# A change to a kernel

A Trainium2 kernel in raw Bass. Each change is traced through the code before it is run; then its result is given, and at the end why.

## The inputs

From the reference program:

~~~python
D_MODEL = 1024
BATCH = 1
SEQ = 256
DEPTH = 1
CHUNK = 64
Q_BLOCK = 128
RWKV_WIDTH = D_MODEL // 2
RWKV_HEAD = 64
RWKV_HEADS = RWKV_WIDTH // RWKV_HEAD
DECAY_LORA = 64
AAA_LORA = 64
GATE_LORA = 128
DIFF_WIDTH = D_MODEL - RWKV_WIDTH
DIFF_HEAD = 64
DIFF_HEADS = DIFF_WIDTH // (2 * DIFF_HEAD)
MEM_LEN = 256
XATTN_HEADS = 4
XATTN_HEAD = D_MODEL // XATTN_HEADS
N_EXPERTS = 32
TOP_K = 4
D_FF = D_MODEL
SWIGLU_LIMIT = 7.0
SWIGLU_ALPHA = 1.702
MOE_BLOCK = 256
NORM_EPS = 1e-5
GN_EPS = 64e-5
RWKV_COL_SIZES = (RWKV_WIDTH, RWKV_WIDTH, RWKV_WIDTH, DECAY_LORA, AAA_LORA, GATE_LORA)
SHIFT_COLS = sum(RWKV_COL_SIZES)
IN_COLS = SHIFT_COLS + 3 * DIFF_WIDTH
kernel_name = "hybrid_rwkv7_diffattn_moe_block"
_drawn_inputs = setup_inputs
def setup_inputs(seed: int = 0) -> dict:
    key = jax.random.key(seed)
    ks = iter(jax.random.split(key, 40))
    L, D, E, F = DEPTH, D_MODEL, N_EXPERTS, D_FF
    nrm = lambda shape, s: jax.random.normal(next(ks), shape, jnp.float32) * s
    ratio = jnp.linspace(0.0, 1.0, RWKV_WIDTH, dtype=jnp.float32)
    return {
        "x": nrm((BATCH, SEQ, D), 1.0),
        "mem": nrm((BATCH, MEM_LEN, D), 1.0),
        "norm1_g": 1.0 + nrm((L, D), 0.02),
        "w_in": nrm((L, D, IN_COLS), D ** -0.5),
        "mu_shift": jax.random.uniform(next(ks), (L, SHIFT_COLS), jnp.float32),
        "w0": (-6.5 + 5.0 * ratio ** 0.9)[None, :] + nrm((L, RWKV_WIDTH), 0.1),
        "w2": nrm((L, DECAY_LORA, RWKV_WIDTH), 0.1 * DECAY_LORA ** -0.5),
        "a0": nrm((L, RWKV_WIDTH), 0.1),
        "a2": nrm((L, AAA_LORA, RWKV_WIDTH), AAA_LORA ** -0.5),
        "g2": nrm((L, GATE_LORA, RWKV_WIDTH), GATE_LORA ** -0.5),
        "k_k": 0.85 + nrm((L, RWKV_WIDTH), 0.02),
        "k_a": 1.0 + nrm((L, RWKV_WIDTH), 0.02),
        "r_k": nrm((L, RWKV_HEADS, RWKV_HEAD), 0.1),
        "lnx_g": 1.0 + nrm((L, RWKV_WIDTH), 0.02),
        "lnx_b": nrm((L, RWKV_WIDTH), 0.02),
        "lam_q1": nrm((L, DIFF_HEAD), 0.1),
        "lam_k1": nrm((L, DIFF_HEAD), 0.1),
        "lam_q2": nrm((L, DIFF_HEAD), 0.1),
        "lam_k2": nrm((L, DIFF_HEAD), 0.1),
        "subln_g": 1.0 + nrm((L, 2 * DIFF_HEAD), 0.02),
        "w_out": nrm((L, D, D), D ** -0.5),
        "norm2_g": 1.0 + nrm((L, D), 0.02),
        "mem_norm_g": 1.0 + nrm((L, D), 0.02),
        "wq_x": nrm((L, D, D), D ** -0.5),
        "wkv_x": nrm((L, D, 2 * D), D ** -0.5),
        "wo_x": nrm((L, D, D), D ** -0.5),
        "norm3_g": 1.0 + nrm((L, D), 0.02),
        "router_w": nrm((L, D, E), D ** -0.5),
        "router_b": nrm((L, E), 0.01),
        "moe_w1": nrm((L, E, D, 2 * F), D ** -0.5),
        "moe_b1": nrm((L, E, 2 * F), 0.01),
        "moe_w2": nrm((L, E, F, D), F ** -0.5),
        "moe_b2": nrm((L, E, D), 0.01),
        "final_g": 1.0 + nrm((D,), 0.02),
    }
def setup_inputs(seed=0):
    import zlib
    import numpy as np
    out = dict(_drawn_inputs(seed))
    spreads = {}
    factors = {'w2': 4.234,
     'k_k': 4.781,
     'k_a': 2.906,
     'lnx_g': 2.67,
     'norm2_g': 5.141,
     'mem_norm_g': 4.244,
     'moe_b1': 38.543,
     'moe_b2': 44.625,
     'final_g': 8.089,
     'norm3_g': 3.971,
     'router_b': 8.0}
    for name, (base, spread) in spreads.items():
        noise = np.random.default_rng([zlib.crc32(name.encode()), seed]).standard_normal(out[name].shape)
        drawn = base * np.exp(spread * noise) if base else spread * noise
        out[name] = __import__('jax').numpy.asarray(drawn.astype(out[name].dtype))
    for name, factor in factors.items():
        out[name] = (out[name] * factor).astype(out[name].dtype)
    return out
~~~

## The kernel

This version passes the check below. Parts that the changes do not touch are left out, as marked.

~~~python
import itertools
from contextlib import ExitStack
import concourse.bass as bass
from concourse import mybir
F32 = mybir.dt.float32
I32 = mybir.dt.int32
U32 = mybir.dt.uint32
ALU = mybir.AluOpType
ACT = mybir.ActivationFunctionType
AX = mybir.AxisListType
P = 128
T = 256
NT = T // P
D = 1024
KC = D // P
# ... lines 16 to 18 left out
HD = 64
# ... lines 20 to 22 left out
E = 32
# ... lines 24 to 28 left out
EPS = 1e-5
GN_EPS = 64e-5
LAMBDA_INIT = 0.8 - 0.6
XSCALE = (D // XH) ** -0.5
# ... lines 33 to 38 left out
SLOTS = 5
PER = 3
UNITS_ALL = PER * E
TURN = 5
SPLIT = (5, 7)
WCOL = 256
BLK = 64
# ... lines 46 to 60 left out
def program(nc, a, out):
    with ExitStack() as ctx:
        def sb(name, shape, dt=F32):
            return ctx.enter_context(nc.sbuf_tensor(name, shape, dt))
        sems = {}
        def sem(name):
            if name not in sems:
                sems[name] = ctx.enter_context(nc.semaphore(name))
            return sems[name]
# ... lines 70 to 72 left out
        ps = ctx.enter_context(nc.psum_tensor("ps", [P, 8, 512], F32))
        def cut(at, *shape):
            n = 1
            for s in shape:
                n *= s
            assert at + n <= NF
            v = arena[:, at:at + n]
            if len(shape) == 2:
                v = v.rearrange("p (a b) -> p a b", a=shape[0])
            if len(shape) == 3:
                v = v.rearrange("p (a b c) -> p a b c", a=shape[0], b=shape[1])
            if len(shape) == 4:
                v = v.rearrange("p (a b c d) -> p a b c d", a=shape[0], b=shape[1], c=shape[2])
            return v
# ... lines 87 to 99 left out
        H0, XT0, E0, P0, AR0, BT0, KT0, BK0, GT0, QD0 = 0, 2048, 4096, 11264, 14848, 16896, 17920, 18944, 20992, 22016
# ... lines 101 to 158 left out
        xe, xeT, gg, sg, ll, yy = (cut(M0 + 512 * n, 512) for n in range(6))
        ac, acT = sg, gg
        sel = cut(M0 + 3072, NT, BLK)
        selg = cut(M0 + 3200, NT, P)
        GT = cut(M0 + 3456, T)
# ... lines 164 to 167 left out
        fing = cut(M0 + 4480, D)
        flat = lambda v: v.rearrange("p a b -> p (a b)")
        units = [flat(ring[:, 4 * u:4 * u + 4, :]) for u in range(3)] + [cut(XT0, UNIT), cut(BT0, UNIT)]
        ident = sb("ident", [P, P])
        masks = sb("masks", [P, 4, P])
# ... lines 173 to 188 left out
        st = sb("st", [P, 64])
# ... lines 190 to 203 left out
        def chunk(label, bank=None):
# ... lines 205 to 247 left out
        for nm in ("z2", "z3"):
# ... lines 249 to 306 left out
        def begin(pe, name):
# ... lines 308 to 310 left out
            return ps[:, b, :]
        def done(ins, name):
            ins.then_inc(filled[where[name][0]], 1)
        def product(eng, name):
            b, k = where[name]
            eng.wait_ge(filled[b], k)
            return ps[:, b, :]
        def drain(ins, name):
            ins.then_inc(drained[where[name][0]], 1)
        def taken(eng, name):
            b, k = where[name]
            eng.wait_ge(drained[b], k)
        landed = [sem(f"slot{s}_landed") for s in range(PRE)]
        unit_landed = [sem(f"unit{u}_landed") for u in range(SLOTS)]
        uses = [len(range(u, UNITS_ALL, SLOTS)) for u in range(SLOTS)]
        eused = sem("expert_units_used")
# ... lines 327 to 330 left out
        def rows_dma(eng, rows):
            for name, n in rows:
# ... lines 333 to 337 left out
        def _(sp):
            for i in range(NT):
                sp.dma_start(h[:, i, :], a["x"][0, i * P:(i + 1) * P, :]).then_inc(sem(f"x{i}_in"), 16)
            rows_dma(sp, ROWS[7:])
            w1v, w2v = a["moe_w1"], a["moe_w2"]
            H = UNIT // 2
            def unit(n, half=None):
                e, t = n // PER, n % PER
                src, dst = (w1v[e, t] if t < 2 else w2v[e]), units[n % SLOTS]
                return (dst, src) if half is None else (dst[:, half * H:(half + 1) * H], src[:, half * H:(half + 1) * H])
            def load(n, half=None):
                sp.dma_start(*unit(n, half)).then_inc(unit_landed[n % SLOTS], 16)
            def released(n, half=1):
                e, t = n // PER, n % PER
                if t == 0:
                    sp.wait_ge(eused, 3 * e + half + 1)
                elif half == 0:
                    sp.wait_ge(eused, 3 * e + t + 1)
                else:
                    sp.wait_ge(sem("hid_filled" if t == 1 else "yy_filled"), e + 1)
            early = [1, 4]
            for n, (w, c0) in enumerate(PRE_CHUNKS.values()):
                if n >= PRE:
                    product(sp, ORDER[n - PRE])
                sp.dma_start(ring[:, n % PRE, :].rearrange("p (k n) -> p k n", k=KC),
                             mats[w][:, c0:c0 + WCOL].rearrange("(k p) n -> p k n", p=P)).then_inc(landed[n % PRE], 16)
                if n == 1:
                    sp.dma_start(memN[:, :, :], a["mem"][0].rearrange("(i p) d -> p i d", p=P)).then_inc(sem("mem_in"), 16)
                if n == 2:
                    sp.dma_start(lora[0:64, :], a["w2"][0]).then_inc(sem("lora_in"), 16)
                    sp.dma_start(lora[64:128, :], a["a2"][0]).then_inc(sem("lora_in"), 16)
                    sp.dma_start(g2s[:, :], a["g2"][0]).then_inc(sem("lora_in"), 16)
                    sp.dma_start(rws[:, :, :], a["router_w"][0].rearrange("(k p) e -> p k e", p=P)).then_inc(sem("router_in"), 16)
                    sp.dma_start(rbs[:, :], a["router_b"].to_broadcast([P, E])).then_inc(sem("router_in"), 16)
                    for m, name in enumerate(("lam_q1", "lam_k1", "lam_q2", "lam_k2")):
                        sp.dma_start(lamv[:, m, :], a[name].to_broadcast([P, HD])).then_inc(sem("lam_in"), 16)
                if n >= ORDER.index("out0") + PRE and early:
                    if n == ORDER.index("out0") + PRE:
                        sp.wait_ge(sem("mixers_through"), 1)
                        sp.wait_ge(sem("yT_ready"), NT)
                    load(early.pop(0))
            assert not early
            sp.wait_ge(sem("yy_ready"), 1)
            for c in range(2):
                sp.dma_start(yy[c * BLK:c * BLK + E, :], a["moe_b2"][0][:, c * 512:(c + 1) * 512]).then_inc(sem("b2_in"), 16)
            sp.wait_ge(sem("cross_through"), 1)
            load(2)
            product(sp, "kv7")
            product(sp, "wo2")
            product(sp, "wo3")
            load(0)
            for g in range(4):
                sp.dma_start(b1a[g * E:(g + 1) * E, :], a["moe_b1"][0][:, g * 512:(g + 1) * 512]).then_inc(sem("b1_in"), 16)
# ... lines 391 to 397 stand in the diff
                    released(n - SLOTS, 1)
                    sp.dma_start(*unit(n, 1)).then_inc(sem(f"unit{n}_rest_landed"), 16)
# ... lines 400 to 427 stand in the diff
        @block.gpsimd
        def _(pool):
            g = nc.gpsimd
            n = [0]
            def link(ins):
                n[0] += 1
                ins.then_inc(sem("pool_step"), 1)
                pool.wait_ge(sem("pool_step"), n[0])
            link(g.memset(ident[:, :], 0.0))
            link(g.affine_select(out=ident[:, :], in_=ident[:, :], compare_op=ALU.not_equal, fill=1.0, base=0,
# ... lines 438 to 447 left out
            link(g.memset(masks[:, :, :], 1.0))
            for m in range(4):
                v = masks[:, m, :].rearrange("p (c t) -> p c t", t=CH)
# ... lines 451 to 454 left out
                if m:
                    w = masks[:, m, :]
# ... lines 457 to 472 left out
            hv = hselT[:, :, :].rearrange("p j (q c) -> p j q c", q=2)
            link(g.affine_select(out=hv, in_=hv, compare_op=ALU.not_equal, fill=1.0, base=0,
# ... lines 475 to 488 left out
        def _(act):
            s = nc.scalar
            n = [0]
            def link(ins):
                n[0] += 1
                ins.then_inc(sem("act_step"), 1)
                act.wait_ge(sem("act_step"), n[0])
            rows_dma(act, ROWS[0:7])
            def sumsq(src, col):
                for i in range(NT):
                    link(s.activation(squares[:, :], src[:, i, :], ACT.Square, accum_out=st[:, col + i:col + i + 1]))
                act.sem_inc(sem("stat_ready"), 1)
            act.wait_ge(sem("ones_ready"), 1)
            link(s.activation(st[:, 63:64], ones[:, 0:1], ACT.Square))
            for i in range(NT):
                act.wait_ge(sem(f"x{i}_in"), 16)
                link(s.activation(squares[:, :], h[:, i, :], ACT.Square, accum_out=st[:, 2 + i:3 + i]))
# ... lines 506 to 508 left out
            def copy(dst, name, view=None):
                src = product(act, name)
                drain(s.activation(dst, view(src) if view else src, ACT.Copy), name)
            two = lambda v: v.rearrange("p (a b) -> p a b", a=2)
            def unshifted(m):
                src = two(product(act, f"in{m}"))
                for q in range(2):
                    j = 2 * m + q
                    s.activation(pT[:, j, :], src[:, q, :], ACT.Identity, scale=mu1[:, j:j + 1]).then_inc(sem("unshifted_ready"), 1)
# ... lines 518 to 522 left out
            s.activation(pT[:, 13, :], pT[:, 13, :], ACT.Tanh, scale=0.5).then_inc(sem("gd_tanh_ready"), 1)
# ... lines 524 to 544 left out
            s.activation(t1[:, :, :], cs[:, :, :], ACT.Exp, scale=-1.0).then_inc(sem("exp_ready"), 1)
# ... lines 546 to 580 left out
            def exps(u):
# ... lines 582 to 586 left out
                for c in range(2):
                    src = ps[:, where[f"sc{u}{c}"][0], :]
                    for m, hh in enumerate(heads):
                        col = 8 * u + 4 * c + m
                        ins = s.activation(soft[u][:, c, m * w:(m + 1) * w], src[:, m * w:(m + 1) * w], ACT.Exp, scale=DSCALE,
                                           bias=dst_[:, col:col + 1], accum_out=dst_[:, 32 + col:33 + col])
# ... lines 593 to 595 left out
                    taken(act, f"sc{u}{c}")
                act.sem_inc(sem("dexp_ready"), 1)
            def head_outputs(u):
# ... lines 599 to 601 left out
                taken(act, f"od{u}")
                for hh in heads:
                    link(s.activation(osq[:, :], odn[:, i, hh * P:(hh + 1) * P], ACT.Square,
                                      accum_out=st[:, 8 + 4 * i + hh:9 + 4 * i + hh]))
# ... lines 606 to 612 left out
            taken(act, "bo1")
# ... lines 614 to 627 left out
            for i in range(NT):
                for hh in range(DH):
                    link(s.activation(odn[:, i, hh * P:(hh + 1) * P], odn[:, i, hh * P:(hh + 1) * P], ACT.Copy,
                                      scale=st[:, 8 + 4 * i + hh:9 + 4 * i + hh]))
# ... lines 632 to 635 left out
            for i in range(NT):
                o = product(act, f"odT{i}")
                drain(s.activation(xT[:, NP:KC, i * P:(i + 1) * P], four(o), ACT.Copy, scale=lam[:, 5:6]), f"odT{i}")
            act.wait_ge(sem("centred_ready"), 1)
            for hh in range(NH):
                link(s.activation(osq[:, 0:HD], Yn[:, 0, hh * HD:(hh + 1) * HD], ACT.Square, accum_out=st[:, 16 + hh:17 + hh]))
# ... lines 642 to 646 left out
            for j in range(NP):
                r = ROW["lnx_g"] + j
                ins = s.activation(xT[:, j, P:T], o[:, j, :], ACT.Identity, scale=prm[:, r:r + 1], bias=prm[:, r + 4:r + 5])
# ... lines 650 to 652 left out
            act.wait_ge(sem("h_ready"), 1)
# ... lines 654 to 657 left out
            for m in range(XH // 2):
                for i in range(NT):
                    act.wait_ge(sem("xmax_ready"), 2 * m + i + 1)
                    src = two(ps[:, where[f"xs{m}{i}"][0], :])
                    for q in range(2):
                        col = 4 * m + 2 * i + q
                        ins = s.activation(px[m][:, i, q, :], src[:, q, :], ACT.Exp, scale=st[:, 36 + i:37 + i], bias=xst[:, col:col + 1],
                                           accum_out=xst[:, 8 + col:9 + col])
                        if q == 0:
                            link(ins)
                    drain(ins, f"xs{m}{i}")
            copy(vm[:, :, 3 * WCOL:4 * WCOL], "kv7", two)
            for m in range(XH // 2):
                for q in range(2):
                    copy(oT[:, 4 * m + 2 * q:4 * m + 2 * q + 2, :], f"xo{m}{q}", two)
            act.wait_ge(sem("h_ready"), 2)
            sumsq(h, 6)
# ... lines 675 to 681 stand in the diff
                             accum_out=rt[:, 18 + i:19 + i]).then_inc(sem("gexp_ready"), 1)
            product(act, "gateT")
            s.activation(GT[:, :], ps[:, where["gateT"][0], 0:T], ACT.Copy).then_inc(sem("GT_ready"), 1)
            act.wait_ge(sem("xe_filled"), 1)
# ... lines 686 to 705 stand in the diff
            def weights(label):
                n = ORDER.index(label)
                pe.wait_ge(landed[n % PRE], 16 * (n // PRE + 1))
                return ring[:, n % PRE, :].rearrange("p (k n) -> p k n", k=KC)
            def turned_parts(label, src):
                w = weights(label)
                o = begin(pe, label)
                for q in range(2):
                    for k in range(KC):
                        ins = t.matmul(o[:, q * T:(q + 1) * T], w[:, k, q * P:(q + 1) * P], src[:, k, :],
                                       start=(k == 0), stop=(k == KC - 1))
                        if k == KC // 2 - 1:
                            yield
                    if q == 0:
                        yield
                done(ins, label)
                yield
            def turned(label, src):
                for _ in turned_parts(label, src):
# ... lines 725 to 734 left out
            def turn4(name, srcs):
                o = begin(pe, name)
                for q, v in enumerate(srcs):
                    ins = t.transpose(o[:, q * P:(q + 1) * P], v, ident[:, :])
# ... lines 739 to 751 left out
            done(t.transpose(o[:, 0:NROWS], prow[:, :], ident[0:NROWS, 0:NROWS]), "prm")
            for q in range(4):
                taken(pe, f"xT{q}")
# ... lines 755 to 769 left out
            for m in range(2):
                for nm, lo, hi, lw_, rhs in (("lw", 0, 64, lora, 12), ("la", 64, 128, lora, 12), ("lg", 0, 128, g2s, 13)):
                    o = begin(pe, f"{nm}{m}")
# ... lines 773 to 775 left out
                    done(ins, f"{nm}{m}")
# ... lines 777 to 786 left out
            for i in range(NT):
                tok = slice(i * P, (i + 1) * P)
                oL = [begin(pe, f"L{i}{q}") for q in range(2)]
                for hh in range(NH):
                    j, q = hh // 2, hh % 2
                    rows = slice(q * HD, (q + 1) * HD)
# ... lines 793 to 804 left out
            def chunk_products(i):
                tok = slice(i * P, (i + 1) * P)
                for hh in range(NH):
                    j, q = hh // 2, hh % 2
                    rows = slice(q * HD, (q + 1) * HD)
# ... lines 810 to 823 left out
            def scores(u):
# ... lines 825 to 827 left out
                for m, hh in enumerate(heads):
                    for c in range(2):
                        rows = slice(c * HD, (c + 1) * HD)
# ... lines 831 to 913 left out
            for i in range(NT):
                oy = [begin(pe, f"Y{i}{q}") for q in range(2)]
                for c in range(4 * i, 4 * i + 4):
# ... lines 917 to 920 left out
                    if 0 < c < NCH - 1:
                        taken(pe, f"PP{c}")
                        o = [begin(pe, f"S{c}{q}") for q in range(2)]
                        for j in range(NP):
                            for q in range(2):
                                rows = slice(q * HD, (q + 1) * HD)
# ... lines 927 to 932 left out
                    for j in range(NP):
                        for q in range(2):
                            rows = slice(q * HD, (q + 1) * HD)
                            ins = t.matmul(oy[q][r, j * HD:(j + 1) * HD], RhT[rows, j, c * CH:(c + 1) * CH], St[rows, c, j, :],
# ... lines 937 to 939 left out
            for _ in filler:
# ... lines 941 to 951 left out
            for i in range(NT):
                taken(pe, f"odT{i}")
# ... lines 954 to 961 left out
            for q in range(4):
                taken(pe, f"h1T{q}")
            for m in range(4):
                turned(f"wq{m}", x2T)
            for m in range(4):
                taken(pe, f"wq{m}")
                taken(pe, f"kv{m}")
# ... lines 969 to 977 left out
            for m in range(4, 8):
                taken(pe, f"kv{m}")
# ... lines 980 to 983 left out
            for m in range(XH // 2):
                for i in range(NT):
                    taken(pe, f"xp{m}{i}")
# ... lines 987 to 993 left out
            for m in range(XH // 2):
                for q in range(2):
                    taken(pe, f"xo{m}{q}")
# ... lines 997 to 1004 left out
            def router(q):
                for i in range(NT):
                    taken(pe, f"h2T{2 * i + q}")
                for i in range(NT):
                    for k in range(4 * q, 4 * q + 4):
                        ins = t.matmul(logits[i][:, 0:E], x3T[:, k, i * P:(i + 1) * P], rws[:, k, :], start=(k == 0),
                                       stop=(k == KC - 1))
                    if q:
                        done(ins, f"logit{i}")
            router(0)
            pe.wait_ge(sem("h_cols_ready"), 8)
            turn_half("h2", 1, h)
            router(1)
            pe.wait_ge(sem("mask_ready"), 1)
            o = begin(pe, "pos")
            t.matmul(o[:, 0:E], tri[:, :], mask[:, 0, :], start=True, stop=True)
            t.matmul(o[:, E:2 * E], tri[:, :], mask[:, 1, :], start=True, stop=False)
            t.matmul(o[:, E:2 * E], ones[:, :], mask[:, 0, :], start=False, stop=True)
            t.matmul(o[0:1, 2 * E:3 * E], ones[:, 0:1], mask[:, 0, :], start=True, stop=False)
            done(t.matmul(o[0:1, 2 * E:3 * E], ones[:, 0:1], mask[:, 1, :], start=False, stop=True), "pos")
            def gather():
                for i in range(NT):
                    for c in range(2):
                        ins = t.matmul(ps[c * BLK:(c + 1) * BLK, 6, :], sel[:, i, :], h[:, i, c * 512:(c + 1) * 512],
                                       start=(i == 0), stop=(i == NT - 1), skip_group_check=True)
                ins.then_inc(sem("xe_filled"), 1)
            def gather_turn():
                for m in range(4):
                    ins = t.transpose(ps[:, 6, m * P:(m + 1) * P], xe[:, m * P:(m + 1) * P], ident[:, :])
                ins.then_inc(sem("xeT_filled"), 1)
            def gate_turn():
                for i in range(NT):
                    ins = t.transpose(ps[:, 7, i * P:(i + 1) * P], selg[:, i, :], ident[:, :])
                ins.then_inc(sem("GT_filled"), 1)
            def scatter():
                for i in range(NT):
                    for c in range(2):
                        rows = slice(c * BLK, (c + 1) * BLK)
                        ins = t.matmul(ps[:, 2 * i + c, :], GT[rows, i * P:(i + 1) * P], yy[rows, :], start=False, stop=False,
                                       skip_group_check=True)
                ins.then_inc(sem("scattered"), 1)
            for nm in ("xp10", "xp11", "logit0", "pos"):
                taken(pe, nm)
            pe.wait_ge(sem("sel_ready"), 2)
            gather()
            pe.wait_ge(sem("gates_ready"), 1)
            o = begin(pe, "gateT")
            for i in range(NT):
                ins = t.transpose(o[:, i * P:(i + 1) * P], selg[:, i, :], ident[:, :])
            done(ins, "gateT")
            pe.wait_ge(sem("xe_ready"), 1)
            gather_turn()
            pe.wait_ge(sem("npass_ready"), 1)
            np_ = pe.value_load(npass[0:1, 0:1], min_val=1, max_val=PASSES)
# ... lines 1059 to 1065 stand in the diff
                    n = PER * j + t
                    pe.wait_ge(unit_landed[n % SLOTS], landings[n % SLOTS] * 16 + (n // SLOTS * 16 + 16))
# ... lines 1068 to 1073 stand in the diff
                    for c in range(2):
                        g = slice((2 * b + c) * E, (2 * b + c + 1) * E)
                        t.matmul(ps[c * BLK:(c + 1) * BLK, 4 + b, :], onehot[g, :], b1a[g, :], start=True, stop=False,
                                 tile_position=((2 * b + c) * E, c * BLK), skip_group_check=True)
                pe.wait_ge(sem("xeT_ready"), it + 1)
                for u in range(2):
                    w = arrived(u)
                    for k in range(4 * u, 4 * u + 4):
                        for b in range(2):
                            for c in range(2):
                                f0 = (k % 4) * SLOT + b * F + c * 512
                                col = (k % 4) * P + (k // 4) * BLK
                                ins = t.matmul(ps[c * BLK:(c + 1) * BLK, 4 + b, :], xeT[:, col:col + BLK], w[:, f0:f0 + 512],
# ... lines 1087 to 1107 stand in the diff
                    col = (k % 4) * P + (k // 4) * BLK
                    for c in range(2):
                        f0 = k * D + c * 512
                        ins = t.matmul(ps[c * BLK:(c + 1) * BLK, 7, :], acT[:, col:col + BLK], w[:, f0:f0 + 512],
# ... lines 1112 to 1119 stand in the diff
                return [a] + [b] * (SLOTS - 1)
            with pe.Fori(0, np_) as q_:
                with pe.Fori(0, E // TURN) as r:
                    landings = landings_before(q_, r * PER)
                    first = pe.snap(q_ * E + r * TURN)
                    for j in range(TURN):
                        expert(pe.snap(first + j) if j else first, j, landings, q_)
                landings = landings_before(q_, E // TURN * PER)
                for j in range(E % TURN):
                    expert(pe.snap(q_ * E + (E // TURN * TURN + j)), j, landings, q_, j == E % TURN - 1)
            n_it = pe.snap(np_ * E)
            pe.wait_ge(sem("GT_ready"), n_it + 1)
            pe.wait_ge(sem("yy_ready"), n_it + 1)
# ... lines 1133 to 1141 stand in the diff
            n = [0]
            def link(ins):
                n[0] += 1
                ins.then_inc(sem("dve_step"), 1)
                dve.wait_ge(sem("dve_step"), n[0])
            def dlink(ins, name):
                drain(ins, name)
                taken(dve, name)
            four = lambda x: x.rearrange("p (h k) -> p h k", h=4)
            two = lambda x: x.rearrange("p (a b) -> p a b", a=2)
            def rsqrt(y, x, s1, s2):
                link(v.tensor_scalar(s1, x, -0.5, None, ALU.mult))
                link(v.tensor_scalar(y.bitcast(I32), x.bitcast(I32), -0.5, 1597463007.0, ALU.mult, ALU.add))
                for _ in range(3):
                    link(v.tensor_tensor(s2, y, y, ALU.mult))
                    link(v.tensor_tensor(s2, s2, s1, ALU.mult))
                    link(v.scalar_tensor_tensor(out=y, in0=s2, scalar=1.5, in1=y, op0=ALU.add, op1=ALU.mult))
            def rstd(c0, c1, width, eps):
                x = st[:, c0:c1]
                link(v.tensor_scalar(x, x, 1.0 / width, eps, ALU.mult, ALU.add))
                rsqrt(x, x, wk[:, 0:c1 - c0], wk[:, 32:32 + c1 - c0])
            def take_rows(s, dst, g):
                for i in range(NT):
                    for q in range(2):
                        nm = f"{s}T{2 * i + q}"
                        o = four(product(dve, nm))
                        drain(v.tensor_tensor(dst[:, 4 * q:4 * q + 4, i * P:(i + 1) * P], o, gbc(g, 4 * q, 4), ALU.mult), nm)
            for i in range(NT):
                dve.wait_ge(sem("x_stat_ready"), i + 1)
                rstd(2 + i, 3 + i, D, EPS)
                v.tensor_scalar(xs[:, i, :], h[:, i, :], st[:, 2 + i:3 + i], None, ALU.mult).then_inc(sem("x_scaled"), 1)
# ... lines 1173 to 1177 left out
            link(v.tensor_scalar(mu1[:, :], prm[:, ROW["mu_shift"]:ROW["mu_shift"] + 14], -1.0, 1.0, ALU.mult, ALU.add))
# ... lines 1179 to 1181 left out
            rstd(0, 2, D, EPS)
            for i in range(NT):
                v.tensor_scalar(memN[:, i, :], memN[:, i, :], st[:, i:i + 1], None, ALU.mult).then_inc(sem("mem_scaled"), 1)
            dve.wait_ge(sem("const_ready"), 1)
            shifts = [0]
            def shift(m):
# ... lines 1188 to 1190 left out
                for q in range(2):
                    j = 2 * m + q
                    mu = prm[:, ROW["mu_shift"] + j:ROW["mu_shift"] + j + 1]
                    ins = v.scalar_tensor_tensor(out=pT[:, j, 1:T], in0=src[:, q, 0:T - 1], scalar=mu, in1=pT[:, j, 1:T],
                                                 op0=ALU.mult, op1=ALU.add)
# ... lines 1196 to 1199 left out
            pr = lambda nm, j: prm[:, ROW[nm] + j:ROW[nm] + j + 1]
# ... lines 1201 to 1210 left out
            link(v.tensor_scalar(pT[:, 13, :], pT[:, 13, :], 0.5, 0.5, ALU.mult, ALU.add))
# ... lines 1212 to 1276 left out
            def masked(i):
                for hh in range(NH):
                    o = product(dve, f"LGMH{i}{hh}")
                    drain(v.tensor_tensor(LGMH[:, i, hh, :], o, masks[:, :, :].rearrange("p a b -> p (a b)"), ALU.mult), f"LGMH{i}{hh}")
# ... lines 1281 to 1327 left out
            for q in range(4):
                i, h0 = q // 2, 4 * (q % 2)
                o = four(product(dve, f"z3{q}"))
                drain(v.tensor_tensor(Zf[:, i, h0:h0 + 4, :], o, Z1[:, i, h0:h0 + 4, :], ALU.add), f"z3{q}")
            for i in range(NT):
                o = four(product(dve, f"Rh{i}"))
                drain(v.tensor_tensor(RhT[:, :, i * P:(i + 1) * P], o, AR[:, :, i, 1, :], ALU.add), f"Rh{i}")
# ... lines 1335 to 1359 left out
            for c in range(1, NCH - 1):
# ... lines 1361 to 1363 left out
                for q in range(2):
                    rows = slice(q * HD, (q + 1) * HD)
# ... lines 1366 to 1398 left out
            def take_half(s, q, dst, g):
                for i in range(NT):
                    nm = f"{s}T{2 * i + q}"
                    o = four(product(dve, nm))
                    drain(v.tensor_tensor(dst[:, 4 * q:4 * q + 4, i * P:(i + 1) * P], o, gbc(g, 4 * q, 4), ALU.mult), nm)
            def residual(w, s, dst, g):
                for m in range(4):
                    o = two(product(dve, f"{w}{m}"))
                    hv = h[:, :, m * WCOL:(m + 1) * WCOL]
# ... lines 1408 to 1411 left out
                dve.sem_inc(sem("h_ready"), 1)
                take_half(s, 1, dst, g)
            v.memset(yy[:, :], 0.0).then_inc(sem("yy_ready"), 1)
# ... lines 1415 to 1434 left out
            for m in range(XH // 2):
                for i in range(NT):
                    nm = f"xp{m}{i}"
# ... lines 1438 to 1449 left out
            for i in range(NT):
                drain(v.scalar_tensor_tensor(out=lg[:, i, :], in0=product(dve, f"logit{i}")[:, 0:E], scalar=st[:, 6 + i:7 + i],
                                             in1=rbs[:, :], op0=ALU.mult, op1=ALU.add), f"logit{i}")
            for i in range(NT):
                taken(dve, f"logit{i}")
# ... lines 1455 to 1481 left out
            link(v.scalar_tensor_tensor(out=queue[:, :, :], in0=o[:, 0:NT * E].rearrange("p (i e) -> p i e", i=NT), scalar=1.0,
                                        in1=mask[:, :, :], op0=ALU.add, op1=ALU.mult))
            link(v.tensor_scalar(post[:, :, 0, :], queue[:, :, :], -1.0, None, ALU.add))
            postv = [post[:, i, :, :].rearrange("p k e -> p (k e)") for i in range(NT)]
            for i in range(NT):
                v.tensor_scalar(sel[:, i, :], iota[:, 0:BLK], postv[i][:, 0:1], st[:, 6 + i:7 + i], ALU.is_equal, ALU.mult).then_inc(sem("sel_ready"), 1)
            link(v.reduce_max(rt[0:1, 48:49], o[0:1, 2 * E:3 * E], AX.X))
            link(v.tensor_scalar(rt[0:1, 49:50], rt[0:1, 48:49], float(BLK), 1.0, ALU.is_gt, ALU.add))
            for k in range(2, PASSES):
                link(v.tensor_scalar(rt[0:1, 50:51], rt[0:1, 48:49], float(k * BLK), None, ALU.is_gt))
                link(v.tensor_tensor(rt[0:1, 49:50], rt[0:1, 49:50], rt[0:1, 50:51], ALU.add))
            dlink(v.tensor_copy(npass[0:1, 0:1], rt[0:1, 49:50]), "pos")
            dve.sem_inc(sem("npass_ready"), 1)
            for k in range(1, PASSES + 1):
                ins = v.tensor_scalar(post[:, :, k, :], queue[:, :, :], -1.0 - BLK * k, None, ALU.add)
# ... lines 1497 to 1499 left out
            def take_block():
                v.tensor_tensor(xeT[:, :].rearrange("p (m c t) -> p m c t", m=4, c=2),
                                ps[:, 6, :].rearrange("p (m c t) -> p m c t", m=4, c=2), gains, ALU.mult).then_inc(sem("xeT_ready"), 1)
# ... lines 1503 to 1505 left out
            with dve.Fori(0, np_) as q_:
                with dve.Fori(0, E) as e:
                    it = dve.snap(q_ * E + e)
                    dve.wait_ge(sem("GT_ready"), it + 1)
                    for i in range(NT):
                        v.tensor_scalar(selg[:, i, :], iota[:, :], postv[i][:, bass.ds(it, 1)], gate[:, i, bass.ds(e, 1)],
                                        ALU.is_equal, ALU.mult).then_inc(sem("selg_ready"), 1)
                    dve.wait_ge(sem("xe_filled"), it + 1)
                    for i in range(NT):
                        v.tensor_scalar(sel[:, i, :], iota[:, 0:BLK], postv[i][:, bass.ds(it + 1, 1)], st[:, 6 + i:7 + i], ALU.is_equal, ALU.mult)\
                            .then_inc(sem("sel_ready"), 1)
                    dve.wait_ge(sem("hid_filled"), it + 1)
                    v.tensor_scalar(gg[:, :], ps[:, 4, :], 7.0, None, ALU.min).then_inc(sem("gate_ready"), 1)
                    v.tensor_scalar(ll[:, :], ps[:, 5, :], 7.0, -7.0, ALU.min, ALU.max).then_inc(sem("lin_read"), 1)
                    v.tensor_copy(onehot[:, :], identE[:, bass.ds(e + 1, 1)].to_broadcast([P, BLK])).then_inc(sem("onehot_ready"), 1)
                    dve.wait_ge(sem("lin_read"), it + 2)
                    dve.wait_ge(sem("gate_ready"), it + 1)
                    v.scalar_tensor_tensor(out=ll[:, :], in0=ll[:, :], scalar=1.0, in1=gg[:, :], op0=ALU.add, op1=ALU.mult)\
                        .then_inc(sem("swi_step"), 1)
                    dve.wait_ge(sem("swi_step"), it + 1)
                    dve.wait_ge(sem("sig_ready"), it + 1)
                    v.tensor_tensor(ac[:, :], ll[:, :], sg[:, :], ALU.mult).then_inc(sem("ac_ready"), 1)
                    dve.wait_ge(sem("xeT_filled"), it + 2)
# ... lines 1529 to 1548 stand in the diff
def kernel(**inputs):
    import numpy as _np
    import concourse.bacc as _bacc
    from concourse import mybir as _mybir
    from concourse.bass_utils import run_bass_kernel_spmd as _run
    nc = _bacc.Bacc("TRN2", target_bir_lowering=False, num_devices=1)
    arrays, aps = {}, {}
    packed = {
        "moe_w1": lambda v: v[0].reshape(E, 2, 4, P, 2 * F).transpose(0, 1, 3, 2, 4).reshape(E, 2, P, UNIT),
        "moe_w2": lambda v: v[0].reshape(E, KC, P, D).transpose(0, 2, 1, 3).reshape(E, P, UNIT),
# ... lines 1559 to 1564 left out
    out = nc.dram_tensor("out_0", (1, T, D), F32, kind="ExternalOutput").ap()
# ... lines 1566 to 1568 left out
~~~

## The check

Each version is built for the chip and then run in the instruction-level simulator with its race detector on. The run must end, and the outputs must be finite and agree with the reference within bounds. A version can fail by a data race, a semaphore race, a deadlock, NaN or inf, wrong values, a read of memory that it has not written, or a refusal by the build. The simulator fills memory that was never written with NaN and refuses most reads of bytes that still belong to an earlier tile.

## Change 1, to the kernel above

~~~diff
--- before.py
+++ after.py
@@ -391,7 +391,12 @@
             sp.dma_start(fing[:, :], a["final_g"].unsqueeze(0).to_broadcast([P, D])).then_inc(sem("fing_in"), 16)
             product(sp, "logit1")
             load(3)
-            for n in range(SLOTS, UNITS_ALL - 1):
+            def load_last():
+                for n in range(UNITS_ALL - PER, UNITS_ALL):
+                    yield n
+                    load(n, 0)
+                    sp.dma_start(*unit(n, 1)).then_inc(sem(f"last{n % PER}_rest_landed"), 16)
+            for n in range(SLOTS, UNITS_ALL - PER):
                 if n in SPLIT:
                     released(n - SLOTS, 0)
                     load(n, 0)
@@ -400,28 +405,28 @@
                 else:
                     released(n - SLOTS)
                     load(n)
-            released(UNITS_ALL - 1 - SLOTS)
-            load(UNITS_ALL - 1, 0)
-            sp.dma_start(*unit(UNITS_ALL - 1, 1)).then_inc(sem("last_rest_landed"), 16)
+            for n in load_last():
+                released(n - SLOTS)
             sp.wait_ge(sem("npass_ready"), 1)
             np_ = sp.value_load(npass[0:1, 0:1], min_val=1, max_val=PASSES)
             with sp.If(np_ > 1):
                 with sp.Fori(1, np_) as q:
                     sp.wait_ge(sem("yy_filled"), q * E)
-                    for n in range(UNITS_ALL):
+                    def released_again(n):
+                        e, t = n // PER, n % PER
+                        if t == 0:
+                            sp.wait_ge(eused, q * (3 * E) + (3 * e + 2))
+                        else:
+                            sp.wait_ge(sem("hid_filled" if t == 1 else "yy_filled"), q * E + (e + 1))
+                    for n in range(UNITS_ALL - PER):
                         if n >= SLOTS:
-                            e, t = (n - SLOTS) // PER, (n - SLOTS) % PER
-                            if t == 0:
-                                sp.wait_ge(eused, q * (3 * E) + (3 * e + 2))
-                            else:
-                                sp.wait_ge(sem("hid_filled" if t == 1 else "yy_filled"), q * E + (e + 1))
-                        if n < UNITS_ALL - 1:
-                            load(n)
-                    load(UNITS_ALL - 1, 0)
-                    sp.dma_start(*unit(UNITS_ALL - 1, 1)).then_inc(sem("last_rest_landed"), 16)
+                            released_again(n - SLOTS)
+                        load(n)
+                    for n in load_last():
+                        released_again(n - SLOTS)
             for i in range(NT):
                 for c in range(2):
-                    sp.wait_ge(sem("y_ready"), 2 * i + c + 1)
+                    sp.wait_ge(sem("y1_ready" if i else "y_ready"), c + 1)
                     sp.dma_start(out[0, i * P:(i + 1) * P, c * 512:(c + 1) * 512], h[:, i, c * 512:(c + 1) * 512])\
                       .then_inc(sem("out_written"), 16)
             sp.wait_ge(sem("out_written"), 64)
@@ -675,7 +680,7 @@
             for nm in ("wo2", "wo3", "h2T0", "h2T1"):
                 taken(act, nm)
             for b in range(4):
-                s.activation(ps[:, b, :], masks[:, :, :].rearrange("p a b -> p (a b)"), ACT.Copy, scale=0.0).then_inc(sem("sums_zeroed"), 1)
+                s.activation(ps[:, b, :], h[:, b // 2, b % 2 * 512:(b % 2 + 1) * 512], ACT.Copy).then_inc(sem("sums_begun"), 1)
             act.wait_ge(sem("top_ready"), 1)
             for i in range(NT):
                 s.activation(rt[:, 24 + 4 * i:28 + 4 * i], rt[:, 8 * i:8 * i + 4], ACT.Exp, bias=rt[:, 16 + i:17 + i],
@@ -686,20 +691,36 @@
             s.activation(xe[:, :], ps[:, 6, :], ACT.Copy).then_inc(sem("xe_ready"), 1)
             act.wait_ge(sem("npass_ready"), 1)
             np_ = act.value_load(npass[0:1, 0:1], min_val=1, max_val=PASSES)
+            def sigmoid(it):
+                act.wait_ge(sem("gate_ready"), it + 1)
+                s.activation(sg[:, :], gg[:, :], ACT.Sigmoid, scale=1.702).then_inc(sem("sig_ready"), 1)
+            def take_gathered(it):
+                act.wait_ge(sem("GT_filled"), it + 1)
+                s.activation(GT[:, :], ps[:, 7, 0:T], ACT.Copy).then_inc(sem("GT_ready"), 1)
+                act.wait_ge(sem("xe_filled"), it + 2)
+                s.activation(xe[:, :], ps[:, 6, :], ACT.Copy).then_inc(sem("xe_ready"), 1)
+            def take_turned(it):
+                act.wait_ge(sem("acT_filled"), it + 1)
+                s.activation(acT[:, :], ps[:, 7, :], ACT.Copy).then_inc(sem("acT_ready"), 1)
             with act.Fori(0, np_) as q:
-                with act.Fori(0, E) as e:
+                with act.Fori(0, E - 1) as e:
                     it = act.snap(q * E + e)
-                    act.wait_ge(sem("gate_ready"), it + 1)
-                    s.activation(sg[:, :], gg[:, :], ACT.Sigmoid, scale=1.702).then_inc(sem("sig_ready"), 1)
-                    act.wait_ge(sem("GT_filled"), it + 1)
-                    s.activation(GT[:, :], ps[:, 7, 0:T], ACT.Copy).then_inc(sem("GT_ready"), 1)
-                    act.wait_ge(sem("xe_filled"), it + 2)
-                    s.activation(xe[:, :], ps[:, 6, :], ACT.Copy).then_inc(sem("xe_ready"), 1)
-                    act.wait_ge(sem("acT_filled"), it + 1)
-                    s.activation(acT[:, :], ps[:, 7, :], ACT.Copy).then_inc(sem("acT_ready"), 1)
-            for i in range(NT):
-                act.wait_ge(sem("h_ready"), 3 + i)
-                s.activation(cut(P0 + i * D, D), h[:, i, :], ACT.Square, accum_out=st[:, 32 + i:33 + i]).then_inc(sem("out_stat_ready"), 1)
+                    sigmoid(it)
+                    take_gathered(it)
+                    take_turned(it)
+                it = act.snap(q * E + (E - 1))
+                take_gathered(it)
+                sigmoid(it)
+                take_turned(it)
+            for i in range(NT):
+                act.wait_ge(sem("sum_ready"), 2 * i + 2)
+                s.activation(cut(P0 + i * D, D), ps[:, 2 * i:2 * i + 2, :].rearrange("p a b -> p (a b)"), ACT.Square,
+                             accum_out=st[:, 32 + i:33 + i]).then_inc(sem("out_stat_ready"), 1)
+            act.wait_ge(sem("scaled_by_gain"), 2)
+            act.wait_ge(sem("out_rstd_ready"), 1)
+            for c in range(2):
+                hv = h[:, 0, c * 512:(c + 1) * 512]
+                s.activation(hv, hv, ACT.Copy, scale=st[:, 36:37]).then_inc(sem("y_ready"), 1)
         @block.tensor
         def _(pe):
             t = nc.tensor
@@ -1059,7 +1080,7 @@
             taken(pe, "h2T2")
             pe.wait_ge(sem("GT_ready"), 1)
             pe.wait_ge(sem("b2_in"), 32)
-            pe.wait_ge(sem("sums_zeroed"), 4)
+            pe.wait_ge(sem("sums_begun"), 4)
             pe.wait_ge(sem("b1_in"), 64)
             def expert(it, j, landings, q_, last=False):
                 def arrived(t):
@@ -1068,6 +1089,20 @@
                     if n in SPLIT:
                         pe.wait_ge(sem(f"unit{n}_rest_landed"), 16)
                     return units[n % SLOTS]
+                def rest_arrived(t):
+                    if last:
+                        pe.wait_ge(sem(f"last{t}_rest_landed"), q_ * 16 + 16)
+                def move():
+                    pe.wait_ge(sem("GT_ready"), it + 1)
+                    pe.wait_ge(sem("yy_ready"), it + 1)
+                    scatter()
+                    pe.wait_ge(sem("selg_ready"), it * 2 + 2)
+                    gate_turn()
+                    pe.wait_ge(sem("sel_ready"), it * 2 + 4)
+                    gather()
+                def turn_gathered():
+                    pe.wait_ge(sem("xe_ready"), it + 2)
+                    gather_turn()
                 pe.wait_ge(sem("onehot_ready"), it + 1)
                 pe.wait_ge(sem("lin_read"), it + 1)
                 for b in range(2):
@@ -1087,21 +1122,22 @@
                                                start=False, stop=(k == KC - 1), skip_group_check=True)
                         if k in (1, 3):
                             ins.then_inc(eused, 1)
+                        if k in (1, 5):
+                            rest_arrived(u)
+                    if last and u == 0:
+                        move()
                 ins.then_inc(sem("hid_filled"), 1)
-                pe.wait_ge(sem("GT_ready"), it + 1)
-                pe.wait_ge(sem("yy_ready"), it + 1)
-                scatter()
-                pe.wait_ge(sem("selg_ready"), it * 2 + 2)
-                gate_turn()
-                pe.wait_ge(sem("sel_ready"), it * 2 + 4)
-                gather()
+                if last:
+                    turn_gathered()
+                else:
+                    move()
                 pe.wait_ge(sem("GT_ready"), it + 2)
                 pe.wait_ge(sem("ac_ready"), it + 1)
                 for m in range(4):
                     ins = t.transpose(ps[:, 7, m * P:(m + 1) * P], ac[:, m * P:(m + 1) * P], ident[:, :])
                 ins.then_inc(sem("acT_filled"), 1)
-                pe.wait_ge(sem("xe_ready"), it + 2)
-                gather_turn()
+                if not last:
+                    turn_gathered()
                 pe.wait_ge(sem("acT_ready"), it + 1)
                 w = arrived(2)
                 for k in range(KC):
@@ -1112,8 +1148,7 @@
                                        start=(k == 0), stop=(k == KC - 1), skip_group_check=True)
                     if k == 3:
                         ins.then_inc(eused, 1)
-                        if last:
-                            pe.wait_ge(sem("last_rest_landed"), q_ * 16 + 16)
+                        rest_arrived(2)
                 ins.then_inc(sem("yy_filled"), 1)
             def landings_before(q_, turns):
                 a, b = (pe.snap(q_ * uses[s] + turns) for s in (0, 1))
@@ -1133,9 +1168,8 @@
             for i in range(NT):
                 for c in range(2):
                     rows = slice(c * BLK, (c + 1) * BLK)
-                    ins = t.matmul(ps[:, 2 * i + c, :], GT[rows, i * P:(i + 1) * P], yy[rows, :], start=False, stop=True,
-                                   skip_group_check=True)
-                ins.then_inc(sem("sum_ready"), 1)
+                    t.matmul(ps[:, 2 * i + c, :], GT[rows, i * P:(i + 1) * P], yy[rows, :], start=False, stop=True,
+                             skip_group_check=True).then_inc(sem("sum_ready"), 1)
         @block.vector
         def _(dve):
             v = nc.vector
@@ -1529,20 +1563,28 @@
                     take_block()
                     dve.wait_ge(sem("yy_filled"), it + 1)
                     v.tensor_copy(yy[:, :], ps[:, 7, :]).then_inc(sem("yy_ready"), 1)
-            for i in range(NT):
-                dve.wait_ge(sem("sum_ready"), i + 1)
-                for c in range(2):
-                    hv = h[:, i, c * 512:(c + 1) * 512]
-                    link(v.tensor_tensor(hv, ps[:, 2 * i + c, :], hv, ALU.add))
-                dve.sem_inc(sem("h_ready"), 1)
-            dve.wait_ge(sem("out_stat_ready"), NT)
-            rstd(32, 34, D, EPS)
             dve.wait_ge(sem("fing_in"), 16)
-            for i in range(NT):
-                for c in range(2):
-                    cols = slice(c * 512, (c + 1) * 512)
-                    v.scalar_tensor_tensor(out=h[:, i, cols], in0=h[:, i, cols], scalar=st[:, 32 + i:33 + i], in1=fing[:, cols],
-                                           op0=ALU.mult, op1=ALU.mult).then_inc(sem("y_ready"), 1)
+            for c in range(2):
+                cols = slice(c * 512, (c + 1) * 512)
+                dve.wait_ge(sem("sum_ready"), c + 1)
+                v.tensor_tensor(h[:, 0, cols], ps[:, c, :], fing[:, cols], ALU.mult).then_inc(sem("scaled_by_gain"), 1)
+            def out_rstd(i):
+                dve.wait_ge(sem("out_stat_ready"), i + 1)
+                x, y, s2 = st[:, 34 + i:35 + i], st[:, 36 + i:37 + i], st[:, 38 + i:39 + i]
+                link(v.tensor_scalar(x, st[:, 32 + i:33 + i], -0.5 / D, -0.5 * EPS, ALU.mult, ALU.add))
+                link(v.tensor_scalar(y.bitcast(I32), x.bitcast(I32), -0.5, 519526879.0, ALU.mult, ALU.add))
+                for _ in range(3):
+                    link(v.scalar_tensor_tensor(out=s2, in0=y, scalar=y, in1=x, op0=ALU.mult, op1=ALU.mult))
+                    link(v.scalar_tensor_tensor(out=y, in0=s2, scalar=1.5, in1=y, op0=ALU.add, op1=ALU.mult))
+                dve.sem_inc(sem("out_rstd_ready"), 1)
+                return y
+            out_rstd(0)
+            y = out_rstd(1)
+            for c in range(2):
+                cols = slice(c * 512, (c + 1) * 512)
+                dve.wait_ge(sem("sum_ready"), 3 + c)
+                v.scalar_tensor_tensor(out=h[:, 1, cols], in0=ps[:, 2 + c, :], scalar=y, in1=fing[:, cols], op0=ALU.mult,
+                                       op1=ALU.mult).then_inc(sem("y1_ready"), 1)
 _INS = ["x", "mem", "norm1_g", "w_in", "mu_shift", "w0", "w2", "a0", "a2", "g2", "k_k", "k_a", "r_k", "lnx_g", "lnx_b",
         "lam_q1", "lam_k1", "lam_q2", "lam_k2", "subln_g", "w_out", "norm2_g", "mem_norm_g", "wq_x", "wkv_x", "wo_x",
         "norm3_g", "router_w", "router_b", "moe_w1", "moe_b1", "moe_w2", "moe_b2", "final_g"]
~~~

### Trace

1. The hunks in order.
 - SP: the last three units (n = 93, 94, 95) load in halves; second halves signal `last0/1/2_rest_landed`. The later-pass loop gets `released_again`. The output wait is split into `y_ready` and `y1_ready`.
 - ACT: banks 0..3 are seeded with `h` instead of zeros, semaphore `sums_begun`. The expert loop is peeled at e = E-1 with `take_gathered` before `sigmoid`. The final square reads PSUM, and ACT scales `h[:, 0]`.
 - PE: `rest_arrived`, `move`, `turn_gathered`; the last expert does `move()` between u=0 and u=1. Each final scatter matmul increments `sum_ready`.
 - DVE: the tail is rewritten with `scaled_by_gain`, `out_rstd` and `y1_ready`.

2. Unit numbering. UNITS_ALL = 96, PER = 3, SLOTS = 5. Slots of 93, 94, 95 are 3, 4, 0. `load_last` is a generator: it yields n, the body runs `released(n - SLOTS)`, then resuming runs the loads. Order per n is release, half 0, half 1. For n = 93 it waits on 88: e = 29, t = 1, so `hid_filled >= 30`. For 94 it waits on 89: t = 2, `yy_filled >= 30`. For 95 it waits on 90: e = 30, t = 0, `eused >= 92`. The main loop covers 5..92, with 5 and 7 split inside it. Every n is loaded once.

3. `eused` counts. Per expert, u=0 gives k = 1, 3 and u=1 gives none (k = 4..7), and w2 gives k = 3: three in all. Unit t=0 is finished after two increments, so 3·30+2 = 92 means expert 30 has finished w1 part 0. The placement of `rest_arrived` does not change the increments.

4. Half boundaries. H = UNIT/2. A w1 unit holds k%4 slots of 2F each; half 0 holds k%4 = 0, 1. `rest_arrived(u)` comes after k = 1 (u=0) and k = 5 (u=1), before k = 2 and 6. For w2, k = 0..3 is half 0 and `rest_arrived(2)` follows k = 3. The wait is `q_*16+16`: pass 0 gives 16, pass 1 gives 32. Each half signal fires once per pass on its own name. Could a later pass's DMA reach the count early? SP issues pass 1's last units after `hid_filled` or `yy_filled` of that pass, so the earlier waits are past. The first halves still add 16 to `unit_landed`, one per use, so `landings` keeps its meaning.

5. Do two DMAs in flight share `unit_landed[s]`? Unit 93 on slot 3 follows unit 88 on slot 3, and its release requires expert 29's hidden products, which waited for 88. The rest half of 93 goes to `last0`. For the next pass, unit 3 waits on slot 3 only after `yy_filled >= q*E`, by which time PE has waited for all halves. That is closed by `sp.wait_ge(sem("yy_filled"), q * E)`.

6. `released_again` in a later pass: n = 93..95 use `q*E + (e+1)` and `q*96 + 3e+2`, as before. n < 5 has no wait beyond the pass wait. `load(n)` for SPLIT units in later passes is a whole load, and PE's `unit{n}_rest_landed >= 16` stays true. Unit 95 used to be half-loaded in both passes and still is.

7. `last` on PE. `expert(..., j == E % TURN - 1)`: E = 32, TURN = 5, E % TURN = 2, so j = 1 gives it = q·32+31. `n = PER*j + t` is relative: j = 1 gives n = 3, 4, 5 inside `arrived`. The slot is n % 5 = 3, 4, 0. Absolute 93 % 5 = 3, matching because 90 % 5 = 0. `n in SPLIT` holds for n = 5, whose unit5 rest wait is already satisfied. `rest_arrived(t)` names last0, 1, 2 for t = 0, 1, 2, and SP uses n % PER = 0, 1, 2. The names agree.

8. The last expert's `move()` between u=0 and u=1. It waits `GT_ready >= it+1`: the first GT copy gave 1 and each iteration adds one, so it+1 comes from expert it-1. `yy_ready >= it+1`: the memset gave 1 and each expert's yy copy gives one, so it+1 is expert it-1's yy. `scatter()` writes banks 0..3, disjoint from the open accumulations in banks 4 and 5. `gate_turn` waits `selg_ready >= 2it+2`, and DVE writes selg after `GT_ready >= it+1`, not depending on `hid_filled`.

9. `gather()` waits `sel_ready >= 2it+4`. sel starts at 2; DVE iteration it writes two after `xe_filled >= it+1`, giving 2+2(it+1) = 2it+4. That also precedes the `hid_filled` wait on DVE. So `move()` needs nothing from u=1 and there is no cycle there. Gather writes bank 6, which `take_block` for this expert read before `xeT_ready >= it+1`; PE waited on that before u=0. Bank 7 is written by `gate_turn`: the last reader was DVE's yy copy of expert it-1, covered by `yy_ready >= it+1`.

10. ACT at the last expert. `take_gathered(it)` waits `GT_filled >= it+1`, from `gate_turn`, then copies GT. Scatter finished reading the old GT before `gate_turn` completed, since PE matmuls complete in order. Next `xe_filled >= it+2`, then xe is copied. The old xe was read by `gather_turn` of it-1, whose increment `xeT_filled` precedes this in PE order. Then `sigmoid` waits `gate_ready`, which needs `hid_filled`, which needs u=1. PE does u=1 after `move()` without needing ACT. It can proceed.

11. After u=1 PE runs `turn_gathered()`: waits `xe_ready >= it+2`, given by ACT's `take_gathered` before sigmoid. It writes bank 6; the xe copy has been read out, and `xe_ready` orders that. DVE's read of bank 6 comes at `xeT_filled >= it+2`. DVE's `take_block` writes xeT after this. In the ordinary path `gather_turn` came after `acT_filled`; here it comes before, while PE's u=1 matmuls have issued and, by PE order, read xeT before `gather_turn` completes. So no WAR. DVE reaches `take_block` after ac anyway.

12. Bank 7 order at the last expert: `gate_turn` writes; ACT reads into GT; PE waits `GT_ready >= it+2` before transposing ac to bank 7. ACT copies acT at `acT_filled >= it+1`. acT aliases gg (`ac, acT = sg, gg`). ACT's sigmoid reads gg, and DVE reads gg in the swi step before `ac_ready`. Those are covered by `ac_ready` before the transpose. ac overwrites sg after `sig_ready`, so that order also holds. sigmoid writes sg for the new expert: the previous ac was read by PE's transposes, whose `acT_filled` ACT waited on.

13. Final `GT_ready >= n_it+1` and `yy_ready >= n_it+1`: counts remain one per expert. ACT loop sum: E-1 peeled plus one per pass = 32. `it = act.snap(q * E + (E - 1))` lies inside the q loop by indentation.

14. `has_written` for the banks 0..3 seed. Scatter uses `start=False`, and ACT writes do not set bits. With a zero seed either bit state was safe; now a clear bit means the first scatter overwrites `h`, dropping the residual. What state do the bits have? The previous users of banks 0..3 matter: `wo2`, `wo3`, `h2T0`, `h2T1` are awaited by ACT. In `turned_parts`, two groups q=0 (columns 0..255) and q=1 (256..511) share a bank. q=1's k=0 start clears the whole bank, then sets columns 256..511. Columns 0..255 would then be clear after a `turned` product.

15. The last writer of each bank: are those names banks 0..3, and is each last writer full width? `h2T0`, `h2T1` are `turn_half`/transposes in four pieces q = 0..3 of 128 columns. Each transpose with start flag would clear the bank and set only its 128 columns, leaving columns 0..383 clear. `wo2`, `wo3` were residual products taken as `two(product(...))`, [P, 2, 256], covering two groups per bank; their loop is elided, and might be one i-group per half. In each case the second `start=True` clears the first half's bits. The names waited on number four, one per bank 0..3, hence these are the last users.

16. Does a later PE instruction set the bits before scatter? Between `taken(h2T0…)` and the first scatter: logits and pos go to other banks ("xp10", "xp11", "logit0", "pos" are awaited before banks 6, 7 and 4, 5), gather to 6, gateT to 5. ACT's seed completes, and `pe.wait_ge(sem("sums_begun"), 4)` leads to experts; scatter is the first matmul in these banks. Lines 1059 onward show only waits before the experts. Nothing visible sets bits.

17. Result of the first scatter. Expert 0's `yy` was memset to 0, so `yy[rows]` gives a zero product: with bit clear it overwrites `h` by 0 and sets the bit; where set it adds 0. So columns with clear bits lose the residual h entirely. The simulator follows written-bits. Earlier the residual was added by DVE at the end (`ps + hv`), so the old version did not rely on the bits. Could the transposes set all bits? `t.transpose` has no start argument in the printed calls; in fp32 it sets bits on its own columns. Whether its flag clears the bank is the open matter. If it clears, three quarters of banks with h2T lose h. Even if not, the wo banks need their whole width set: residual uses `o` as [P, 2, 256], where the i=0 and i=1 groups are each 256 columns with K accumulation in one bank, most plausibly `start=(k==0)` per group. Those lines (997 to 1004 and nearby) are left out.

18. Magnitudes if lost: h has order one per element, so the sum and its mean square are grossly wrong. The error stays finite.

19. Tail check. ACT squares two banks [P, 1024] for i=0 after `sum_ready >= 2`, while DVE reads bank 0 after `sum_ready >= 1` into `h[:, 0]`. DVE could read banks 0 and 1 while ACT reads them: DVE's c=1 multiply waits only `sum_ready >= 2`, as ACT's square does. ACT ← bank 0..1 and DVE ← bank 1 at once, all quadrants. The Trainium skill's PSUM page says reads against reads by two engines on one bank × quadrant raise the collision. No semaphore separates them. For i=1 ACT squares banks 2, 3 and DVE waits `out_rstd(1)` after `out_stat_ready >= 2`, so those are separate.

20. Does the check's detector count read-read? The check lists a bank conflict as a race only if it models it. The pair touches the same bank with nothing ordering it. Earlier in the passing code, DVE reads of `ps[:, 6]` and ACT reads of it are separated by semaphores, and `gg`/`ll` are both DVE; no printed read-read overlap proves tolerance. The hardware fault is real, though two reads form no ordinary data race.

21. Rest of the tail: rsqrt constant. x = -0.5(ms/D + eps); the bits as int32 are negative-signed: value = -2^31 + b(|x|). Times -0.5 = 2^30 - b/2; plus 519526879 gives 1593268703 - b/2. With |x| = m/2, b(|x|) = b(m) - 2^23, half is 4194304: 1593268703 + 4194304 = 1597463007 - b(m)/2. This matches the constant. Newton: s2 = y²·x = -0.5my², (s2+1.5)·y, correct.

22. Output: ACT scales `h[:, 0]` after `scaled_by_gain >= 2` and `out_rstd_ready >= 1`, using `st[:, 36]`. `st[:, 36]` and 37 were attention scales, long done. `y_ready` 1, 2 by ACT and `y1_ready` 1, 2 by DVE. DVE writing `h[:, 0]` follows PE gathers of h by PE order through `sum_ready`, and ACT's seed reads of h through `sums_begun`.

23. Weighing. The peeled last expert and half loads close. The seed of `h` by ACT into banks whose bits were cleared by earlier multi-group products is wrong on every schedule that leaves bits clear; the final read-read overlap on banks 0 and 1 comes later and may not be flagged. The forecast is finite outputs missing the residual in part of the columns, with passing possible only if the hidden bank history leaves all bits set.

Verdict before the run: it gives wrong values (chance of passing: 30 in 100).

### Result

The version failed with a data race.

~~~text
PsumBankConflict: PSUM bank conflict (core 0): Activation READ(ps) and the earlier DVE READ(ps) both use PSUM bank 0, partitions 0-31, and nothing orders them: the earlier instruction is DVE instruction #757 and engine Activation is only synchronized with DVE instructions through #756.
Prior Instruction I-4590 : DVE TensorTensor wait:S[sum_ready]>=1 out=[dt.float32@arena_set:[[25088, 128], [1, 512]]] in=[dt.float32@ps_set:[[4096, 128], [1, 512]], dt.float32@arena_set+15744:[[25088, 128], [1, 512]]] op=AluOpType.mult  update:S[scaled_by_gain]++1
Current Instruction I-1238 : ACT Activation wait:S[sum_ready]>=2 out=[dt.float32@arena_set+11264:[[25088, 128], [1, 1024]], dt.float32@st_set+32:[[64, 128], [1, 1]]] in=[dt.float32@ps_set:[[4096, 128], [1, 1024]], 0, 1, 0] func=ActivationFunctionType.Square  update:S[out_stat_ready]++1
~~~

## Trying a fix

Step 19 found it: ACT #I-1238 reads bank 0 after `sum_ready` >= 2, unordered with DVE #I-4590 (`sum_ready` >= 1); bank 1 is alike. ACT must await `scaled_by_gain` first. Steps 14 to 17 likely hold too: ACT's nonzero seed sets no written-bits, so PE should seed.

~~~diff
--- before.py
+++ after.py
@@ -678,8 +678,4 @@
             act.wait_ge(sem("h_ready"), 2)
             sumsq(h, 6)
-            for nm in ("wo2", "wo3", "h2T0", "h2T1"):
-                taken(act, nm)
-            for b in range(4):
-                s.activation(ps[:, b, :], h[:, b // 2, b % 2 * 512:(b % 2 + 1) * 512], ACT.Copy).then_inc(sem("sums_begun"), 1)
             act.wait_ge(sem("top_ready"), 1)
             for i in range(NT):
@@ -713,9 +709,9 @@
                 sigmoid(it)
                 take_turned(it)
+            act.wait_ge(sem("scaled_by_gain"), 2)
             for i in range(NT):
                 act.wait_ge(sem("sum_ready"), 2 * i + 2)
                 s.activation(cut(P0 + i * D, D), ps[:, 2 * i:2 * i + 2, :].rearrange("p a b -> p (a b)"), ACT.Square,
                              accum_out=st[:, 32 + i:33 + i]).then_inc(sem("out_stat_ready"), 1)
-            act.wait_ge(sem("scaled_by_gain"), 2)
             act.wait_ge(sem("out_rstd_ready"), 1)
             for c in range(2):
@@ -1081,5 +1077,9 @@
             pe.wait_ge(sem("GT_ready"), 1)
             pe.wait_ge(sem("b2_in"), 32)
-            pe.wait_ge(sem("sums_begun"), 4)
+            for nm in ("wo2", "wo3", "h2T0", "h2T1"):
+                taken(pe, nm)
+            for b in range(4):
+                t.matmul(ps[:, b, :], ident[:, :], h[:, b // 2, b % 2 * 512:(b % 2 + 1) * 512], start=True, stop=False,
+                         skip_group_check=True)
             pe.wait_ge(sem("b1_in"), 64)
             def expert(it, j, landings, q_, last=False):
~~~

DVE's reads of banks 0 and 1 now finish before ACT squares them; DVE waits on nothing from ACT before those reads, so no cycle arises. Banks 2 and 3 were ordered by `out_stat_ready`. The identity matmuls with `start=True` cover all 512 columns, so data and bits agree before `scatter`. The remaining risk is an unprinted use of banks 0 to 3, or a tail fault that the conflict hid. Chance of passing: 84 in 100.

The patched version passed the check.

The run confirms that the patched version passes; it was not run on a chip. The wait on `scaled_by_gain` cures the conflict and gives up overlap of ACT's first square with DVE's gain products. Moving the seed from ACT to PE, a guess at left-out lines, was not tested alone. "Steps 14 to 17 likely hold too" is partly false: in step 17 the memset does not make the first product zero, since `moe_b2` is in `yy` by then. "DVE waits on nothing from ACT before those reads" is too broad: in the expert loop DVE waits on `GT_ready` and `sig_ready` from ACT, but ACT signals those before its new wait, so there is still no cycle.

## Why change 1 failed

The rule that decides the case stands on the Trainium skill's PSUM page: two engines may not access one bank × quadrant at once, reads against reads included. The passing kernel before the change had DVE alone read the sums, and ACT squared `h` in SBUF after `h_ready`.

A chip would be exposed too: the page measured a ScalarE read with a VectorE read raising `PSUM_COLLISION`, status 1004, with readers mostly getting wrong data when the streams overlap.

The trace in hindsight. Step 19 found the exact pair and cited the rule. Step 20 then discounted it: "two reads form no ordinary data race". The result counts the PSUM bank conflict as a data race. Step 23 ranked it below the seed and guessed it "may not be flagged". Even with both faults present, a conflict met in the run comes before any comparison of outputs.

Step 15 took its mapping of names to banks as settled, although the `where` assignment and the residual products are left out. The concern in steps 14 to 17 is sound in kind: ACT writes set no written-bits, and a nonzero seed needs them set or its value is overwritten. The earlier zero seed was safe either way.

No run shows the values of the failing version, so the lost residual and step 18's size of the error are not established. The patched version seeds through PE with `start=True`, which is right in either state of the bits; its pass does not show that the old seed gave wrong values.

Step 17 is false where it calls the first scatter's product zero: after the memset, SP loads `moe_b2` into rows of `yy`, and PE waits for `b2_in` 32 before the experts. Where a bit is clear, that product would replace `h`, whatever its value.

To carry over. When a tail moves from SBUF copies to reading PSUM directly on two engines, list the accesses, reads and writes, to each bank × quadrant, and check that semaphores order any two engines' accesses there, directly or through another engine; a shared producer count does not order its two consumers, and two reads conflict. When a zero PSUM seed written by ACT or DVE becomes nonzero, show that the written-bits are set on every seeded column and quadrant when the first accumulating matmul arrives, or seed through PE with `start=True`.
